# A change to a kernel

A Trainium2 kernel in Tile. Each change is traced through the code before it is run; then its result is given, and at the end why.

## The inputs

From the reference program:

~~~python
D_MODEL = 1024
BATCH = 1
SEQ = 1024
DEPTH = 1
GRID_W = 64
CTX_LEN = 256
N_MIXERS = 3
MIX_SHORTCONV = 0
MIX_HYENA = 1
MIX_ATTN = 2
CONV_W = 3
EPS = 1e-6
HY_ORDER = 2
HY_EMB = 33
HY_BANDS = (HY_EMB - 1) // 2
HY_FILTER_HIDDEN = 64
HY_FAST_DECAY = 0.3
HY_SLOW_DECAY = 1.5
HY_TARGET = 1e-2
HEAD_DIM = 128
N_Q_HEADS = D_MODEL // HEAD_DIM
N_KV_HEADS = 2
Q_PER_KV = N_Q_HEADS // N_KV_HEADS
AXIS_DIM = HEAD_DIM // 2
ROPE_THETA = 10000.0
Q_BLOCK = 128
N_EXPERTS = 16
EC_CAPACITY_FACTOR = 2
D_EXPERT = D_MODEL
CHUNK = 64
D_MLSTM = D_MODEL // 2
D_POOL = D_MODEL - D_MLSTM
N_HEADS = 4
HEAD_DIM_2 = D_MLSTM // N_HEADS
CONV_WIDTH = 4
POOL_WINDOWS = (2, 4, 8, 16)
N_POOL_GROUPS = len(POOL_WINDOWS)
POOL_GROUP_DIM = D_POOL // N_POOL_GROUPS
N_EXPERT_GROUPS = 4
EXPERTS_PER_GROUP = 8
N_EXPERTS_2 = N_EXPERT_GROUPS * EXPERTS_PER_GROUP
TOP_K = 2
D_EXPERT_2 = D_MODEL // 2
MOE_BLOCK = 128
COL_U = 0
COL_V = COL_U + D_MLSTM
COL_O = COL_V + D_MLSTM
def setup_inputs(seed=0):
    out = dict(first_inputs(seed))
    for name, value in second_inputs(seed + 1).items():
        if name != "x":
            out[name + "_2"] = value
    return out
def setup_inputs(seed=0):
    import zlib
    import numpy as np
    out = dict(_drawn_inputs(seed))
    spreads = {}
    factors = {'conv_b_2': 2.721,
     'b_igate_2': 64.0,
     'mlstm_norm_g_2': 4.834,
     'b_pool_2': 2.708,
     'b_router_group_2': 12.265,
     'b_router_expert_2': 4.507,
     'final_g_2': 7.713}
    for name, (base, spread) in spreads.items():
        noise = np.random.default_rng([zlib.crc32(name.encode()), seed]).standard_normal(out[name].shape)
        drawn = base * np.exp(spread * noise) if base else spread * noise
        out[name] = jnp.asarray(drawn.astype(out[name].dtype))
    for name, factor in factors.items():
        out[name] = (out[name] * factor).astype(out[name].dtype)
    return out
~~~

## The kernel

This version passes the check below. Parts that the changes do not touch are left out, as marked.

~~~python
from collections import deque
from contextlib import ExitStack
import concourse.bass as bass
import concourse.bass_isa as bass_isa
import concourse.tile as tile
from concourse import mybir
from concourse.masks import make_identity
from concourse._compat import with_exitstack
DependencyInfo, DependencyClass, DependencyReason = mybir.DependencyInfo, mybir.DependencyClass, mybir.DependencyReason
F32 = mybir.dt.float32
F32R = mybir.dt.float32r
BF16 = mybir.dt.bfloat16
I32 = mybir.dt.int32
U32 = mybir.dt.uint32
AF = mybir.ActivationFunctionType
OP = mybir.AluOpType
AX = mybir.AxisListType
P = 128
T = 1024
D = 1024
NT = T // P
KC = D // P
EPS = 1e-6
BIG = 1e30
N_EXP1 = 16
N_GRP, N_PER = 4, 8
N_EXP2 = N_GRP * N_PER
CAP = 128
N_FIRST = 3
PAIRS_AT = (5, 10, 15, 20)
HALF_AT = (26, 27, 28, 29, 30, 31)
QUARTER_AT = (6,7,11,12,16,17,21,22,25,24)
WHOLE_AT = tuple(s for s in range(N_FIRST, N_EXP2) if s not in PAIRS_AT + HALF_AT + QUARTER_AT)
KINDS = [(0, 256)]
for n, m in ((PAIRS_AT, 128), (WHOLE_AT, 64), (HALF_AT, 32), (QUARTER_AT, 128)):
    KINDS.append((KINDS[-1][0] + len(n), m))
SMALL = {**dict.fromkeys(HALF_AT, 64), **dict.fromkeys(QUARTER_AT, 32)}
# ... lines 38 to 43 stand in the diff
class Loader:
    def __init__(self, tc):
        self.tc, self.nc = tc, tc.nc
        self.issued = deque(maxlen=N_FLIGHT)
        self.todo = deque()
        self.ready = deque()
        self.pools = []
        self.held = {}
        self.credit = 1 << 30
    def add_pool(self, pool, n, size):
        self.pools.append([pool, n, size, 0])
    def drop_pools(self):
        del self.pools[2:]
    def queue(self, key, shape, src, only=None):
        self.todo.append((key, shape, src, only))
    def pump(self, credit=None, engine=None):
        if credit is not None:
            self.credit = credit
        while self.todo and self.credit:
            only = self.todo[0][3]
            p = next((p for i, p in enumerate(self.pools) if p[3] < p[1] and (only in (None, p[0]) or only == "behind" and i > 1)), None)
            if p is None:
                return
            self.credit -= 1
            key, shape, src, _ = self.todo.popleft()
            n = 1
            for s in shape[1:]:
                n *= s
            assert n <= p[2]
            t = p[0].tile([P, p[2]], F32, tag="raw", name="raw")
            v = t[:, :n]
            if len(shape) == 3:
                v = v.rearrange("p (a b) -> p a b", a=shape[1])
            ins = (engine or self.nc.sync).dma_start(v, src() if callable(src) else src).ins
            if len(self.issued) == N_FLIGHT:
                self.tc.add_manual_dep(ins, self.issued[0].name, DependencyInfo(DependencyClass.Sync, DependencyReason.DATA),
                                       reason="few loads in flight")
            self.issued.append(ins)
            p[3] += 1
            self.ready.append((key, v, p))
    def is_ready(self, key):
        return any(r[0] == key for r in self.ready)
    def take(self, key):
        i, (_, v, p) = next((i, r) for i, r in enumerate(self.ready) if r[0] == key)
        del self.ready[i]
        self.held[key] = p
        return v
    def done(self, key, keep=False):
        p = self.held.pop(key)
        if not keep:
            p[3] -= 1
            self.pump()
    def give_back(self, pool, n):
        next(p for p in self.pools if p[0] is pool)[3] -= n
        self.pump()
@with_exitstack
def kernel_body(ctx, tc, a, out):
    nc = tc.nc
    PSUM = bass.MemoryType.PSUM
    const = ctx.enter_context(tc.tile_pool(name="const", bufs=1))
    dram = ctx.enter_context(tc.tile_pool(name="dram", bufs=1, space=bass.MemoryType.DRAM))
    rawA = ctx.enter_context(tc.tile_pool(name="rawA", bufs=2))
    rawS = ctx.enter_context(tc.tile_pool(name="rawS", bufs=2))
    ctx.enter_context(tc.manual_schedule())
    def sub_pool(stack, name, bufs=1, side=None):
        return stack.enter_context(tc.tile_pool(name=name, bufs=bufs, reuse_waits="tile", side=side))
    banks = {}
    def psum_pools(stack, **bufs):
        for name, n in bufs.items():
            banks[name] = stack.enter_context(tc.tile_pool(name=f"ps_{name}", bufs=n, space=PSUM, reuse_waits="tile"))
    def mm_ps(kind="mm"):
        return banks[kind].tile([P, 2, 512], F32, tag=kind, name=kind)
    def aux_ps(n=512, kind="aux"):
        return banks[kind].tile([P, n], F32, tag=kind, name=kind)
    def keep_warm(n):
        ps = mm_ps()
        for _ in range(n):
            nc.tensor.matmul(ps[:, 0], C["onesB"], C["onesB"][:, None, :].to_broadcast([P, 4, P]), start=True, stop=True)
    def use_ln_exp():
        nc.scalar.preload_act_table_set("natural_log_exp_and_others")
# ... lines 124 to 160 left out
    C = {}
    def routing_consts():
        def tl(name, shape, dt=F32):
            C[name] = const.tile(shape, dt, name=name)
            return C[name]
        def iota(t, n, base=0, mult=0):
            nc.gpsimd.iota(t, pattern=[[1, n]], base=base, channel_multiplier=mult, allow_small_or_imprecise_dtypes=True)
        io = tl("io", [P, P])
        iota(io, P)
        nc.gpsimd.iota(tl("pcol", [P, 1]), pattern=[[0, 1]], base=0, channel_multiplier=1, allow_small_or_imprecise_dtypes=True)
        before = tl("before", [P, P])
        nc.gpsimd.affine_select(before, ones, pattern=[[1, P]], compare_op=OP.is_gt, fill=0.0, base=0, channel_multiplier=-1)
        nc.gpsimd.tensor_copy(tl("beforeB", [P, P], BF16), before)
        nc.gpsimd.tensor_copy(tl("onesB", [P, P], BF16), ones)
        same = tl("same", [P, P])
# ... lines 176 to 178 left out
        nc.vector.tensor_scalar(same, d, 0.0, None, op0=OP.is_equal)
# ... lines 180 to 189 left out
        ps = aux_ps()
        nc.tensor.transpose(ps[:, :16], c8, ident[:16, :16])
        nc.vector.tensor_copy(ccol, ps[:, :16])
    def turned_rows(pool, srcs):
        n = 8 * len(srcs)
        rows = pool.tile([n, P], F32, name="rows")
        for i, src in enumerate(srcs):
            nc.scalar.dma_start(rows[i * 8:i * 8 + 8], src.rearrange("(k p) -> k p", p=P))
        ps = aux_ps()
        nc.tensor.transpose(ps[:, :n], rows, ident[:n, :n])
# ... lines 200 to 266 left out
        for tt in tts:
# ... lines 268 to 277 left out
        ps = aux_ps()
# ... lines 279 to 281 left out
    def first_units(hls, ps, hT, ready, n=2):
# ... lines 283 to 285 left out
        for i, (k, half) in enumerate(steps):
# ... lines 287 to 290 left out
    def proj_half(ps, hl, hT, half, n=P):
# ... lines 292 to 294 left out
        ps = mm_ps()
# ... lines 296 to 305 left out
    def mix_out(stack, b, y, parts, wo0, w_key, resid, g_row, mods, router, n_log, L, after_wo0, bias=None, ready=lambda tt: None, beside=lambda tt: None):
# ... lines 307 to 321 left out
        def constants():
            nc.vector.scalar_tensor_tensor(arow, arow, 1.0, tmp, op0=OP.add, op1=OP.mult)
            nc.vector.scalar_tensor_tensor(mcol[:, 0], mcol[:, 0], 1.0, mcol[:, 1], op0=OP.add, op1=OP.mult)
            nc.vector.tensor_tensor(rsc, router, mcol[:, 0, :, None].to_broadcast([P, KC, n_log]), op=OP.mult)
            nc.gpsimd.tensor_copy(shb, mcol[:, 2, :, None].to_broadcast([P, KC, P]))
# ... lines 327 to 333 left out
        def turn(tt):
            xr = xrs.pop(tt)
            ps = mm_ps()
            xTs[tt] = pool.tile([P, KC, P], F32, tag="h2T", name="xT", bufs=2)
# ... lines 338 to 341 left out
        def logits(tt):
            xT = xTs.pop(tt)
            o = lg[:, tt * n_log:(tt + 1) * n_log]
            for k in range(KC):
                nc.tensor.matmul(o, xT[:, k], rsc[:, k], start=k == 0, stop=k == KC - 1)
# ... lines 347 to 364 left out
        for tt in range(NT):
# ... lines 366 to 369 left out
            def add_half(h, ps):
# ... lines 371 to 373 left out
                nc.scalar.activation(t1[:, c], xr[:, c], AF.Square, scale=float(D) ** -0.5, accum_out=ss[:, h:h + 1])
# ... lines 375 to 418 left out
    class Experts:
        def __init__(self, pool, xpool, src, acc, g_row, fdim, n_x, wide=1):
            self.pool, self.xpool, self.src, self.acc, self.g_row, self.fdim = pool, xpool, src, acc, g_row, fdim
            self.n_x, self.wide = n_x, wide
# ... lines 423 to 425 left out
        def tile(self, tag, shape, bufs, dt=F32):
            pool = self.xpool if tag in ("xg", "xT", "hid") else self.pool
            return pool.tile([P] + shape, dt, tag=tag, name=tag, bufs=bufs)
        def gather(self, idx, m=P):
            x = self.tile("xg", [D], self.n_x)
            nc.gpsimd.indirect_dma_start(out=x[:m], out_offset=None, in_=self.src,
                                         in_offset=bass.IndirectOffsetOnAxis(ap=idx[:m], axis=0),
                                         bounds_check=T - 1, oob_is_err=False)
            return x
        def scatter(self, y, idx, m=P):
            nc.gpsimd.indirect_dma_start(out=self.acc, out_offset=bass.IndirectOffsetOnAxis(ap=idx[:m], axis=0),
                                         in_=y[:m], in_offset=None, compute_op=OP.add,
                                         bounds_check=T - 1, oob_is_err=False)
        def block(self, x, k, tag):
            q = 2048 // (D if tag == "hT" else self.fdim)
            return x.rearrange("t (c p q) -> t c q p", p=P, q=q)[:, k // q, k % q]
        def transposed(self, x, n, tag):
            t = self.tile(tag, [2, n, P], self.wide, F32R)
# ... lines 444 to 450 left out
        def transposed_few(self, x, n, tag, m):
# ... lines 452 to 454 left out
            t = self.tile(tag, [2, n, P], self.wide)[:, 0, :, :m]
# ... lines 456 to 459 left out
        def product_few(self, sT, ws, ps, k, last):
            m = sT.shape[2]
            split = P // 2 // m
            for i, w in enumerate(ws):
                at = i * (P // 2) + k % split * m
                nc.tensor.matmul(ps[at:at + m], sT[:, k], w, start=k < split, stop=k > last - split)
        def few_sums(self, ps, m, outs):
            if m == P // 2:
                for i, o in enumerate(outs):
# ... lines 469 to 471 left out
            t = self.tile("whole", [512], 1)
            for at in (P // 2, 0):
                nc.scalar.copy(t[at:at + m], ps[at + m:at + 2 * m])
            for i in (1, 0):
                at = i * (P // 2)
                nc.vector.tensor_tensor(t[at:at + m] if outs[i] is None else outs[i], ps[at:at + m], t[at:at + m], op=OP.add)
            return t[:m]
        def product(self, sT, hl, ps, ks, last):
            for i, k in enumerate(ks):
                mm3(ps, sT[:, 0, k], sT[:, 1, k], hl[:, 0, i], hl[:, 1, i], k == 0, k == last)
    def chunks(e, wg, wu, wd, fdim):
        b = {}
        for kind, w, kdim, n in (("g", wg, D, fdim), ("u", wu, D, fdim), ("d", wd, fdim, D)):
# ... lines 485 to 487 left out
    def run_experts(hlp, blocks, route):
        n = len(blocks)
        units = []
        for i, kind in unit_order(n):
            units += [(i, kind, c) for c in blocks[i][kind]] if kind in "gud" else [(i, kind, None)]
        todo = deque((u[2][0], part) for u in units if u[2] is not None and not blocks[u[0]].get("small") for part in range(N_PARTS))
        hls, raws = deque(), {}
        def ahead(lo=nc.vector):
            if todo and (todo[0][1] or ld.is_ready(todo[0][0])):
                key, part = todo.popleft()
                if part == 0:
                    raws[key] = ld.take(key)
                raw = raws[key]
                raw = raw[:, part].rearrange("p (h f) -> p h f", h=2) if raw.shape[2] == D else raw[:, part * KP:(part + 1) * KP]
                hl = hlp.tile([P, 2, KP, 512], F32R, tag="hl", name="hl")
                split(hl, raw, lo)
                if part == N_PARTS - 1:
                    ld.done(key)
                hls.append(hl)
        def gather_next():
            if subs:
                s = subs.popleft()
                if "before" in s:
                    s["before"]()
                s["x"] = ex.gather(s["src"], s.get("m", P))
        def take_x(i):
            if i < n:
                for s in blocks[i]["subs"]:
                    s["xT"] = ex.turned(s, "x", KC, "xT")
                for _ in blocks[i]["subs"]:
                    gather_next()
        def meanwhile():
            for _ in range(N_PARTS):
                ahead(nc.gpsimd)
        ex, late = route(meanwhile)
        fd = ex.fdim
        subs = deque(s for b in blocks for s in b["subs"])
        for _ in range(ex.n_x):
            gather_next()
        ld.pump(1 << 30, nc.gpsimd)
        if ex.pool is not None:
            ex.row()
        while len(hls) < 2 * N_PARTS and len(hls) < N_SPLIT:
            ahead(nc.gpsimd)
        next(late, None)
        take_x(0)
        ps, gate_raw = None, None
        def few(i, kind, c):
            nonlocal ps, gate_raw
            s = blocks[i]["subs"][0]
            m = s["m"]
            key, _, ci, n_ch, _ = c
            raw = ld.take(key)
            if key[2] == "g":
                gate_raw = key, raw
                if ci == 0:
                    ps = mm_ps()[:, 0]
                return
            if kind == "u":
                for b in range(4):
                    ex.product_few(s["xT"], (raw[:, b], gate_raw[1][:, b]), ps, ci * 4 + b, 7)
                ld.done(gate_raw[0])
            else:
                if ci == 0:
                    ps = mm_ps()[:, 0]
                for b in range(2):
                    ex.product_few(s["hT"], [raw[:, b, h * 512:(h + 1) * 512] for h in range(2)], ps, ci * 2 + b, 3)
            ld.done(key)
            for _ in range(N_PARTS):
                if len(hls) < N_SPLIT:
                    ahead()
            if ci < n_ch - 1:
                return
            if kind == "u":
                s["hid"] = hid = ex.tile("hid", [fd], ex.wide)[:m]
                if m == P // 2:
                    nc.scalar.activation(hid, ps[m:], AF.Silu)
                    nc.vector.tensor_tensor(hid, ps[:m], hid, op=OP.mult)
                else:
                    up = ex.few_sums(ps, m, (None, hid))
                    nc.scalar.activation(hid, hid, AF.Silu)
# ... lines 569 to 574 stand in the diff
                s["keep"](upper, s, 1)
                return
            y = ex.tile("yo", [D], ex.wide)
            if m == P // 2:
                ex.few_sums(ps, m, (None, y[:m, 512:]))
                nc.vector.scalar_tensor_tensor(y[:m, :512], ps[:m], s["gate"][:m], ex.grow[:m, :512], op0=OP.mult, op1=OP.mult)
                nc.vector.scalar_tensor_tensor(y[:m, 512:], y[:m, 512:], s["gate"][:m], ex.grow[:m, 512:], op0=OP.mult, op1=OP.mult)
            else:
                ex.few_sums(ps, m, (y[:m, :512], y[:m, 512:]))
                nc.vector.scalar_tensor_tensor(y[:m], y[:m], s["gate"][:m], ex.grow[:m], op0=OP.mult, op1=OP.mult)
            ex.scatter(y, s["idx"], m)
            if "after" in s:
                s["after"]()
        for n_unit, (i, kind, c) in enumerate(units):
            if n_unit:
                next(late, None)
            bl = blocks[min(i, n - 1)]["subs"]
            if kind == "xT":
                take_x(i)
                continue
            if kind == "hT":
                for s in bl:
                    s["hT"] = ex.turned(s, "hid", fd // P, "hT")
                continue
            if blocks[i].get("small"):
                few(i, kind, c)
                continue
            _, _, ci, n_ch, width = c
            kgs = (fd if kind == "d" else D) // P
            if ci == 0:
                if width == D:
                    ps = [mm_ps() for _ in bl]
                else:
                    two = mm_ps()
                    ps = [two[:, j:j + 1] for j in range(len(bl))]
            for part in range(N_PARTS):
                if len(hls) < N_SPLIT:
                    ahead()
                hl = hls.popleft()
                for j, s in enumerate(bl):
                    sT = s["hT" if kind == "d" else "xT"]
                    if width == D:
                        for h in range(2):
                            ex.product(sT, hl[:, :, h:h + 1], ps[j][:, h], [ci * 2 + part], kgs - 1)
                    else:
                        ex.product(sT, hl, ps[j][:, 0], range(ci * 4 + part * KP, ci * 4 + (part + 1) * KP), kgs - 1)
            if ci < n_ch - 1:
                continue
            for j, s in enumerate(bl):
                p = ps[j].rearrange("p a b -> p (a b)")
                if kind == "g":
                    s["hid"] = ex.tile("hid", [fd], ex.wide)
                    nc.scalar.activation(s["hid"], p, AF.Silu)
                elif kind == "u":
                    nc.vector.tensor_tensor(s["hid"], p, s["hid"], op=OP.mult)
                else:
                    y = ex.tile("yo", [D], ex.wide)
                    nc.vector.scalar_tensor_tensor(y, p, s["gate"], ex.grow, op0=OP.mult, op1=OP.mult)
                    ex.scatter(y, s["idx"])
                    if "after" in s:
                        s["after"]()
    def unit_order(n):
        for i in range(n + 1):
            if i < n:
                yield from ((i, "g"), (i, "u"), (i + 1, "xT"))
            if i > 0:
                yield i - 1, "d"
            if i < n:
                yield i, "hT"
    def chunk_src(w, c, n):
        rows = slice(c * P * 2048 // n, (c + 1) * P * 2048 // n)
        if not isinstance(w, tuple):
            return w[rows, :].rearrange("(p k) f -> p k f", p=P)
        _, w3, i = w
        def src():
            if i not in dyn_ids:
                dyn_ids[i] = nc.values_load(slot_row[0][0:1, i:i + 1], engines=(mybir.EngineType.SP,),
                                            min_val=0, max_val=N_EXP2 - 1)
            return w3[bass.ds(dyn_ids[i], 1), rows, :].rearrange("o (p k) f -> p (o k) f", p=P)
        return src
    dyn_ids, slot_row = {}, {}
    def queue_experts(blocks):
        for i, kind in unit_order(len(blocks)):
            for key, w, c, _, n in blocks[i][kind] if kind in "gud" else ():
# ... lines 659 to 662 left out
    def block1():
# ... lines 664 to 681 left out
        for jp in range(4):
            for jj in ((0, 1) if jp == 0 else (None,)):
                for m, c0 in (("C", D), ("V", 2 * D), ("B", 0)):
# ... lines 685 to 714 left out
        ps = {}
# ... lines 716 to 777 left out
        with ExitStack() as s3:
# ... lines 779 to 787 left out
            for u, (jp, jj, m) in enumerate(units):
# ... lines 789 to 805 left out
                if m == "V":
                    cs = wk.tile([P, T], F32, tag="conv", name="cs", bufs=2)
                    nc.scalar.copy(cs, ps["C"].rearrange("p a b -> p (a b)"))
# ... lines 809 to 820 left out
        blocks = [chunks(e, a["moe_w_gate"][0, e], a["moe_w_up"][0, e], a["moe_w_down"][0, e], D) for e in range(N_EXP1)]
        queue_experts(blocks)
# ... lines 823 to 830 left out
        with ExitStack() as s3:
            more_raw(s3, "rawC1", 7)
            hlp = sub_pool(s3, "xhl1", bufs=N_SPLIT, side="right")
            def route1(meanwhile):
# ... lines 835 to 838 left out
                for e, b in enumerate(blocks):
                    i = picks[:, e, 0:1].bitcast(I32)
                    b["subs"] = [dict(src=i, idx=i, gate=picks[:, e, 1:2])]
                    if e + 1 < N_EXP1:
                        b["subs"][0]["before"] = lambda e=e: fetch(e + 1)
                Q["finish"]()
                return Experts(sub_pool(s3, "xp1"), sub_pool(s3, "xg1"), h_d[0], acc_d[0], mod_d[5:6, :], D, 3), iter(())
            run_experts(hlp, blocks, route1)
        sw.close()
        ld.drop_pools()
    def route_tokens(pool, lgv, picks, meanwhile):
# ... lines 850 to 856 left out
        V.tensor_tensor(af, lgv, mx[:, :, None].to_broadcast([P, NT, E]), op=OP.subtract)
# ... lines 858 to 860 left out
        V.tensor_tensor(af, af, mx[:, :, None].to_broadcast([P, NT, E]), op=OP.mult)
# ... lines 862 to 868 left out
        ps = aux_ps()
# ... lines 870 to 882 left out
        V.tensor_scalar(lst[:, :, 0].bitcast(I32), ixs, C["tile0f"], None, op0=OP.add)
# ... lines 884 to 908 left out
        ps = aux_ps()
        nc.tensor.matmul(ps[:, 0:1], C["same"][:E, :], thr, start=True, stop=True)
# ... lines 911 to 914 left out
        V.tensor_scalar(cur[1], vals, th, 0.0, op0=OP.is_equal, op1=OP.add, accum_out=eq)
        ps = aux_ps()
        nc.tensor.matmul(ps[:, 0:1], C["same"], gt, start=True, stop=False)
        nc.tensor.matmul(ps[:, 0:1], C["prev"], eq, start=False, stop=True)
        V.tensor_scalar(q, ps[:, 0:1], -1.0, float(CAP), op0=OP.mult, op1=OP.add)
        V.scalar_tensor_tensor(q, q, 0.0, eq, op0=OP.max, op1=OP.min)
        V.tensor_tensor(num, q, gt, op=OP.add)
        ps = aux_ps()
        nc.tensor.matmul(ps[:, 0:1], C["prev"], num, start=True, stop=True)
# ... lines 924 to 926 left out
        ps = aux_ps()
        nc.tensor.matmul(ps[:, 0:P], ones, dg, start=True, stop=True)
        keep_warm(38)
        at = tl([P], "at")
        V.scalar_tensor_tensor(at, C["io"], float(P), ps[:, 0:P], op0=OP.mult, op1=OP.subtract)
        V.scalar_tensor_tensor(at, ps[:, 0:P], C["pcol"], at, op0=OP.is_le, op1=OP.mult)
        sl = tl([E], "sl")
        V.tensor_reduce(sl, at.rearrange("p (t e) -> p e t", t=NT), axis=AX.X, op=OP.max)
        place = const.tile([P, E], I32, name="place")
        V.tensor_scalar(place, sl, C["pcol"], None, op0=OP.add)
# ... lines 937 to 942 left out
    def block2_consts():
# ... lines 944 to 956 left out
        for i, (name, src) in enumerate((("convb", "conv_b_2"), ("mng", "mlstm_norm_g_2"), ("msk", "mlstm_skip_2"),
# ... lines 958 to 968 left out
        for g in range(4):
            nc.gpsimd.tensor_scalar(corr[:, g], C["io"][:, 0:16], 1.0, float(2 << g), op0=OP.add, op1=OP.min)
# ... lines 971 to 988 left out
    class Feature:
        def __init__(self, pool, keys, n_ahead=2, keep=()):
            self.pool, self.units, self.hls, self.n, self.keep = pool, keys, deque(), 0, keep
            for _ in range(n_ahead):
                self.ahead()
        def ahead(self):
# ... lines 995 to 1003 left out
            if not first:
                ld.done(("in2", key, g), (key, g) in self.keep)
# ... lines 1006 to 1008 left out
    def block2(x_src):
# ... lines 1010 to 1019 left out
        for tt in range(NT):
# ... lines 1021 to 1056 left out
        bufs = [late.tile([P, T + 16], F32, name=f"late{i}") for i in range(2)]
# ... lines 1058 to 1107 left out
        with ExitStack() as s3:
            psum_pools(s3, half=2, p=2, aux=2)
            ft = Feature(sub_pool(s3, "hlo", bufs=2), [("p", g // 2, g % 2) for g in (3, 2, 1, 0)]
                         + [("o", h // 2, h % 2) for h in range(4)], keep=(("p", 0), ("p", 1)))
# ... lines 1112 to 1147 left out
                ps = aux_ps(kind="half")
                proj_half(ps, hl, hT, half)
                cols = slice(half * 512, (half + 1) * 512)
                if u < 4:
                    nc.scalar.copy(y[:, 7 - u, cols], ps)
                else:
                    so = sigma[u // 2 - 2][:, u % 2, cols]
                    nc.scalar.activation(so, ps, AF.Exp, scale=-1.0)
                    if u < NT - 2:
                        jobs += [recip(so[:, i * 256:(i + 1) * 256]) for i in range(2)]
                if odd:
                    ft.ahead()
                    if u < 4:
                        jobs.append(pooling(3 - u))
                    if u in (1, 3):
                        sigma.append(rawS.tile([P, 2048], F32, tag="raw", name="sigma").rearrange("p (h t) -> p h t", h=2))
                    ml.scores(u)
                    ml.weights(u + 1)
                    ml.skip(u - 1)
                else:
                    ml.project(u)
                    ml.out(u - 2)
                    if u == NT - 1:
                        wo_half(hT[1], "out2", 0, (1,), nc.gpsimd)
                    ml.mix(u - 1)
                    if u == NT - 1:
                        wo_half(hT[1], "out2", 0, (0,))
                more_jobs(2 if slot < NT else 3)
            assert not jobs
            ml.out(NT - 2)
        sv.close()
        psum_pools(ps_stack, mm=3, aux=2)
        def late_mix(tt):
            if tt == NT - 4:
                ml.mix(NT - 1, "mm")
                ml.skip(NT - 1)
            if tt == NT - 2:
                ml.out(NT - 1)
        def ready_tile(tt):
            c = slice(tt * P, (tt + 1) * P)
            for _ in recip(sigma[1][:, :, c]):
                pass
            for i in range(2):
                v = y[:, 2 * i:2 * i + 2, c]
                nc.vector.tensor_tensor(v, v, sigma[i][:, :, c], op=OP.mult)
            if tt == NT - 1:
                ld.give_back(rawS, 2)
        s2.close()
        ws = a["w_expert_gate_2"][0], a["w_expert_up_2"][0], a["w_expert_down_2"][0]
        blocks = [chunks(s, *[w[N_EXP2 - N_FIRST + s] if s < N_FIRST else ("dyn", w, s) for w in ws], 512)
                  for s in range(N_EXP2)]
        for s, b in enumerate(blocks):
            b["small"] = s in SMALL
            if b["small"]:
                b["u"] = [c for both in zip(b["g"], b["u"]) for c in both]
                b["g"] = []
        queue_experts(blocks)
        keep_first_rings(2)
        s4 = ctx.enter_context(ExitStack())
        def after_wo0():
            sw.close()
            Q["stack"].close()
            more_raw(s4, "rawB2", 5)
        with ExitStack() as s3:
            mix_out(s3, 1, y, (slice(4, 8), slice(0, 4)), hT[1], "out2", x_src, mod_d[8:9, :],
                    (mod_d[10], a["norm2_g_2"][0], mod_d[9]), rw, NL, L, after_wo0, rb, ready_tile, late_mix)
        s1.close()
        with ExitStack() as s3:
            more_raw(s4, "rawC2", 5, 3)
            hlp = sub_pool(s4, "xhl2", bufs=N_SPLIT, side="right")
            def route2(meanwhile):
                sl = s3.enter_context(ExitStack())
                r = route_groups(sub_pool(sl, "rtl2", side="right"), sub_pool(s0, "rt2"), L, meanwhile)
                slot_row[0] = r["row"]
                ex_n_x = 2
                s0.close()
                for s, b in enumerate(blocks):
                    cols = [s] + ([N_EXP2 + PAIRS_AT.index(s)] if s in PAIRS_AT else [])
                    b["subs"] = [dict(src=r["src"][:, c:c + 1], idx=r["idx"][:, c:c + 1], gate=r["gate"][:, c:c + 1]) for c in cols]
                    if b["small"]:
# ... lines 1228 to 1235 stand in the diff
                    yield from r["late"]()
                    yield
                    sl.close()
                    ex.pool = sub_pool(s3, "xp2")
                    ex.row()
                return ex, late()
            lists, xs, fin = [], [], {}
            def load_xs(engine):
# ... lines 1244 to 1251 stand in the diff
                        xs.append(pool.tile([P, 2048], F32, tag="raw", name="raw").rearrange("p (t d) -> p t d", t=2))
# ... lines 1253 to 1271 stand in the diff
            run_experts(hlp, blocks, route2)
            r, ex = lists[0]
            ld.drop_pools()
            s4.close()
            nx = nc.values_load(r["nx"][0:1, 0:1], min_val=0, max_val=N_EXTRA)
            with ExitStack() as s5:
                ep = sub_pool(s5, "ep2")
                hlp = sub_pool(s5, "xhl3", bufs=3)
                ex3 = Experts(ep, ep, h_d[1], acc_d[1], None, 512, 1)
                ex3.grow = ex.grow
                with tc.If(nx > 0):
                    further = extra_lists(ep, r)
                    with tc.For_i(0, nx, 1) as i:
                        extra_block(ex3, ep, hlp, i, further, *ws)
                    load_xs(nc.gpsimd)
            fp = sub_pool(s3, "fin")
            ss = fp.tile([P, NT], F32, name="ss")
            use_ln_exp()
            def add(tt):
                ps = mm_ps()
                x, s = xs[tt // 2][:, tt % 2], ss[:, tt:tt + 1]
                on_pe = tt % 2 == 1
                if on_pe:
# ... lines 1295 to 1302 stand in the diff
                    nc.vector.tensor_tensor(x, x, flat(ps), op=OP.add)
                    sums[tt] = x
                junk = fp.tile([P, D], F32, tag="junk", name="junk", bufs=2)
                nc.scalar.activation(junk, sums[tt], AF.Square, accum_out=s)
                rstd_of(s)
            sums = {}
            add(0)
            add(1)
            for tt in range(NT):
                if tt + 2 < NT:
                    add(tt + 2)
                x, s = xs[tt // 2][:, tt % 2], ss[:, tt:tt + 1]
                nc.vector.scalar_tensor_tensor(x, sums[tt], s, fin["g"], op0=OP.mult, op1=OP.mult)
                nc.sync.dma_start(tok_tile(out[0], tt), x)
    gates_out = []
    def mlstm_gates(pool, keep, ifr, tri):
        ps = aux_ps()
        for c in range(NT):
            nc.tensor.transpose(ps[:, c * 8:(c + 1) * 8], ifr[:, c * P:(c + 1) * P], ident[:8, :8])
        ift = pool.tile([P, NT, 8], F32, name="ift")
        nc.vector.tensor_copy(ift, ps[:, :64].rearrange("p (c h) -> p c h", c=NT))
        fv, iv = ift[:, :, 4:8], ift[:, :, 0:4]
        lf = pool.tile([P, NT, 4], F32, name="lf")
        nc.scalar.activation(lf, fv, AF.Abs)
        nc.scalar.activation(lf, lf, AF.Exp, scale=-1.0)
        nc.scalar.activation(lf, lf, AF.Ln, bias=1.0)
        nc.vector.scalar_tensor_tensor(lf, fv, 0.0, lf, op0=OP.min, op1=OP.subtract)
        lf2 = lf.rearrange("p c h -> p (c h)")
        yield
        pb = aux_ps()
        nc.tensor.matmul(pb[:, 0:32], tri, lf2, start=True, stop=True)
        b = pool.tile([P, 32], F32, name="gb")
        nc.vector.tensor_copy(b, pb[:, 0:32])
        z = keep.tile([P, 32], F32, name="gz")
        nc.vector.tensor_tensor(z.rearrange("p (c h) -> p c h", c=NT), iv, b.rearrange("p (c h) -> p c h", c=NT), op=OP.subtract)
        yield
        pz = aux_ps()
        nc.tensor.transpose(pz[:32, :P], z, ident)
        cm = [pool.tile([32, 64 + P], F32, name=f"cm{i}") for i in range(2)]
        for t in cm:
            nc.gpsimd.memset(t[:, 0:64], -3.0e38)
        nc.vector.tensor_copy(cm[0][:, 64:], pz[:32, :P])
        for i in range(7):
            s = 1 << i
            src, dst = cm[i % 2], cm[(i + 1) % 2]
            nc.vector.tensor_tensor(dst[:, 64:], src[:, 64:], src[:, 64 - s:64 - s + P], op=OP.max)
        cmx = cm[1]
        yield
        pr = aux_ps()
        nc.tensor.matmul(pr[0:1, 0:32], cmx[:, 64 + P - 1:64 + P], ident[:32, :32], start=True, stop=True)
        nc.tensor.matmul(pr[0:1, 32:64], ones[:, 0:1], lf2, start=True, stop=True)
        rows = pool.tile([1, 64], F32, name="grows")
        nc.vector.tensor_copy(rows, pr[0:1, 0:64])
        mg = pool.tile([1, 2, 36], F32, name="mg")
        nc.vector.memset(mg[:, 0, 0:4], 0.0)
        for c in range(NT):
            s = slice(c * 4, c * 4 + 4)
            nc.vector.tensor_tensor(mg[:, 1, s], mg[:, 0, s], rows[:, s], op=OP.max)
            nc.vector.tensor_tensor(mg[:, 0, c * 4 + 4:c * 4 + 8], mg[:, 1, s], rows[:, 32 + c * 4:36 + c * 4], op=OP.add)
        yield
        pm = aux_ps()
        nc.tensor.matmul(pm[:32, 0:1], mg[0:1, 0, 0:32], ones[0:1, 0:1], start=True, stop=True)
        mcol = pool.tile([32, 1], F32, name="mcol")
        nc.vector.tensor_copy(mcol, pm[:32, 0:1])
        G = pool.tile([32, P], F32, name="G")
        nc.vector.tensor_scalar(G, cmx[:, 64:], mcol, None, op0=OP.max)
        g_d = dram.tile([32, P], F32, name="g_d")
        nc.sync.dma_start(g_d, G)
        yield
        pg = aux_ps()
        nc.tensor.transpose(pg[:, 0:32], G, ident[:32, :32])
        for i in range(2):
            nc.tensor.matmul(pg[:, 32 + i * 32:64 + i * 32], ones[0:1, :], mg[0:1, i, 0:32], start=True, stop=True)
        gs = pool.tile([P, 96], F32, name="gs")
        nc.vector.tensor_copy(gs, pg[:, :96])
        Gt, mb, gl = gs[:, 0:32], gs[:, 32:64], gs[:, 64:96]
        ex = keep.tile([P, 4, 32], F32, name="gex")
        nc.vector.tensor_tensor(ex[:, 0], mb, Gt, op=OP.subtract)
        nc.vector.tensor_tensor(ex[:, 1], z, gl, op=OP.subtract)
        nc.vector.tensor_tensor(ex[:, 2], mb, gl, op=OP.subtract)
# ... lines 1383 to 1385 left out
    class Mlstm:
# ... lines 1387 to 1392 left out
        def tile(self, name, n, bufs=1, last=False):
            return self.late[name] if last else self.pool.tile([P, 4, n], F32, tag=name, name=name, bufs=bufs)
# ... lines 1395 to 1405 left out
        def project(self, c):
# ... lines 1407 to 1410 left out
            for i in range(3):
# ... lines 1412 to 1417 left out
                if i == 0:
                    nc.scalar.activation(t, pv, AF.Copy, scale=float(P) ** -0.5)
# ... lines 1420 to 1426 left out
            nc.vector.tensor_tensor(vw, self.vt[c], self.gt["w"][:, c * 4:c * 4 + 4, None].to_broadcast([P, 4, P + 1]), op=OP.mult)
# ... lines 1428 to 1443 left out
        def mix(self, c, bank="p"):
# ... lines 1445 to 1478 left out
            nc.vector.tensor_tensor(d["hs"], hn[:, :, 0:P], rr[:, :, None].to_broadcast([P, 4, P]), op=OP.mult)
# ... lines 1480 to 1494 left out
    def routing2_consts(pool):
        G, E, io, pcol = nc.gpsimd, N_EXP2, C["io"], C["pcol"]
        for name, n, p in (("desc", N_GRP, P), ("order", E, E), ("base", 1, E)):
            C[name] = pool.tile([p, n], F32, name=name)
        order = C["order"]
        G.tensor_scalar(C["desc"], io[:, 0:N_GRP], -1.0, float(N_GRP), op0=OP.mult, op1=OP.add)
        turn = {s: i for i, s in enumerate(PAIRS_AT + WHOLE_AT + HALF_AT + QUARTER_AT)}
        for s in range(N_FIRST, E):
            if turn[s] != turn.get(s - 1, E) + 1:
                G.tensor_scalar(order[:, s:], io[:E, s:E], float(turn[s] - s), None, op0=OP.add)
        G.tensor_scalar(order[:, 0:N_FIRST], io[:E, 0:N_FIRST], float(E - N_FIRST), None, op0=OP.add)
        base = C["base"]
# ... lines 1507 to 1509 left out
    def route_groups(late, pool, lgv, meanwhile):
        V, G = nc.vector, nc.gpsimd
# ... lines 1512 to 1516 left out
        def bc(ap, shape):
            return ap.to_broadcast([P] + shape)
        io, pcol = C["io"], C["pcol"]
# ... lines 1520 to 1527 left out
        desc, order, base = (C[n] for n in ("desc", "order", "base"))
# ... lines 1529 to 1531 left out
        G.tensor_scalar(over, io[:E, 0:8], float(P), 0.5, op0=OP.mult, op1=OP.add)
        tok = tl([NT], "tok")
        G.tensor_scalar(tok, io[:, 0:NT], float(P), 1.0, op0=OP.mult, op1=OP.add)
# ... lines 1535 to 1538 left out
        V.tensor_tensor(goh, gl, bc(gm[:, :, None], [NT, N_GRP]), op=OP.is_equal)
        V.tensor_tensor(goh, goh, bc(desc[:, None, :], [NT, N_GRP]), op=OP.mult)
        V.tensor_reduce(f, goh, axis=AX.X, op=OP.max)
        V.tensor_tensor(goh, bc(desc[:, None, :], [NT, N_GRP]), bc(f[:, :, None], [NT, N_GRP]), op=OP.is_equal)
# ... lines 1543 to 1555 left out
        V.tensor_tensor(M, bc(io[:, None, None, 0:E], [2, NT, E]), bc(ei[:, :, :, None], [2, NT, E]), op=OP.is_equal)
# ... lines 1557 to 1563 left out
        nc.tensor.matmul(pr[:, 0, 0:(NT + 1) * E], C["beforeB"], Mb.rearrange("p t e -> p (t e)"), start=True, stop=False)
        for t in range(NT):
            nc.tensor.matmul(pr[:, 0, (t + 1) * E:(NT + 1) * E].rearrange("p (t e) -> p t e", e=E), C["onesB"],
                             Mb[:, t:t + 1].to_broadcast([P, NT - t, E]), start=False, stop=t == NT - 1)
        for t in range(NT):
            nc.tensor.matmul(pc[:E, 0, 0:1], Mb[:, t], C["onesB"][:, 0:1], start=t == 0, stop=t == NT - 1)
# ... lines 1570 to 1572 left out
        V.tensor_tensor(rk, rkv.to_broadcast([P, 2, NT, E]), M, op=OP.mult)
# ... lines 1574 to 1587 left out
        V.scalar_tensor_tensor(xid, bi, float(E), ei, op0=OP.mult, op1=OP.add)
# ... lines 1589 to 1591 left out
        V.tensor_tensor(Bh, bc(io[:, None, None, 0:2 * E], [2, NT, 2 * E]), bc(xid[:, :, :, None], [2, NT, 2 * E]), op=OP.is_equal)
# ... lines 1593 to 1595 left out
        for k in range(2):
            V.tensor_tensor(A[:, k], bc(io[:, None, :], [NT, P]), bc(ci[:, k, :, None], [NT, P]), op=OP.is_equal)
            if k == 1:
                V.tensor_scalar(dk, pc[:E, 1, 0:E], key, 0.0, op0=OP.is_gt, op1=OP.add, accum_out=pos)
        V.tensor_scalar(sel[:, 0:E], order, pos, None, op0=OP.is_equal)
        V.tensor_scalar(sel[:, E:], io[:E, 0:N_PAIR], pos, None, op0=OP.is_equal)
# ... lines 1602 to 1615 left out
        idx = kp([N_SLOT], "idx2", I32)
        far = late.tile([P, N_SLOT], F32, name="farid")
        V.tensor_scalar(far, pi[:, 0:N_SLOT], 0.5, 8192.0, op0=OP.is_lt, op1=OP.mult)
        V.scalar_tensor_tensor(idx, pi[:, 0:N_SLOT], -1.0, far, op0=OP.add, op1=OP.add)
# ... lines 1620 to 1624 left out
        V.memset(room, float(KINDS[0][1]))
        for (_, m0), (at, m) in zip(KINDS, KINDS[1:]):
            V.tensor_scalar(tmp, pos, at - 0.5, float(m - m0), op0=OP.is_gt, op1=OP.mult)
# ... lines 1628 to 1660 left out
        return dict(idx=idx, src=src, gate=gate, row=row, nx=nx, expert=ei, rank=rank, gates=gk, left=left, late=gates)
    def extra_lists(pool, r):
# ... lines 1663 to 1666 left out
        def bc(ap, shape):
            return ap.to_broadcast([P] + shape)
        io, left = C["io"], r["left"]
        ps = mm_ps()
        nc.tensor.matmul(ps[:E, 0, 0:1], C["before"][:E, :E], left[:, 0:1], start=True, stop=True)
# ... lines 1672 to 1684 left out
        V.tensor_tensor(M, bc(io[:, None, 0:E], [K2, E]), bc(ei[:, :, None], [K2, E]), op=OP.is_equal)
# ... lines 1686 to 1701 left out
        for k in range(2):
            V.tensor_scalar(tok[:, k * NT:(k + 1) * NT], io[:, 0:NT], float(P), 1.0, op0=OP.mult, op1=OP.add)
        V.tensor_scalar(tok, tok, C["pcol"], None, op0=OP.add)
        pe = aux_ps()
        for i in range(K2):
# ... lines 1707 to 1709 left out
            V.tensor_scalar(A, io, col[:, s], None, op0=OP.is_equal)
            V.tensor_scalar(B[:, 0], io[:, 0:N_EXTRA], num[:, s], tok[:, s], op0=OP.is_equal, op1=OP.mult)
            V.tensor_scalar(B[:, 1], io[:, 0:N_EXTRA], num[:, s], gk[:, s], op0=OP.is_equal, op1=OP.mult)
            nc.tensor.matmul(pe[:, 0:2 * N_EXTRA], A, B.rearrange("p a b -> p (a b)"), start=i == 0, stop=i == K2 - 1)
        far, gate, idx = tl([N_EXTRA], "xfar"), tl([N_EXTRA], "xgates"), tl([N_EXTRA], "xids", I32)
        V.tensor_scalar(far, pe[:, 0:N_EXTRA], 0.5, 8192.0, op0=OP.is_lt, op1=OP.mult)
        V.scalar_tensor_tensor(idx, pe[:, 0:N_EXTRA], -1.0, far, op0=OP.add, op1=OP.add)
# ... lines 1717 to 1720 left out
        V.tensor_scalar(ge, io[:E, 0:N_EXTRA], end, None, op0=OP.is_ge)
        nc.tensor.matmul(ps[0:1, 0, 4:4 + N_EXTRA], ones[:E, 0:1], ge, start=True, stop=True)
        row = tl([N_EXTRA], "xrow", I32, p=1)
        V.tensor_scalar(row, ps[0:1, 0, 4:4 + N_EXTRA], float(E - 1), None, op0=OP.min)
        return idx, gate, row
    def extra_block(ex, pool, hlp, i, lists, wg, wu, wd):
        ids, gates, row = lists
        e = nc.values_load(row[0:1, bass.ds(i, 1)], engines=(mybir.EngineType.SP,), min_val=0, max_val=N_EXP2 - 1)
        idx = pool.tile([P, 1], I32, tag="xidx", name="xidx", bufs=1)
        nc.vector.tensor_copy(idx, ids[:, bass.ds(i, 1)])
        gate = pool.tile([P, 1], F32, tag="xgate", name="xgate", bufs=1)
        nc.vector.tensor_copy(gate, gates[:, bass.ds(i, 1)])
        xT = ex.transposed(ex.gather(idx), KC, "xT")
        def load(w, h, kg):
            raw = pool.tile([P, 2048], F32, tag="xraw", name="xraw", bufs=2).rearrange("p (a b) -> p a b", a=4)
            q = 2048 // w.shape[2]
            for i in range(4 // q):
                rows = slice(kg * 512 + i * q * P, kg * 512 + (i + 1) * q * P)
                nc.sync.dma_start(raw[:, i * q:(i + 1) * q], w[bass.ds(e, 1), rows, h * 512:(h + 1) * 512]
# ... lines 1740 to 1744 left out
        for w, ps in ((wg, pg), (wu, pu)):
            for kg in range(2):
                ex.product(xT, load(w, 0, kg), ps[:, 0], range(kg * 4, kg * 4 + 4), 7)
        hid = ex.tile("hid", [512], ex.wide)
# ... lines 1749 to 1753 left out
        y = ex.tile("yo", [D], ex.wide)
        nc.vector.scalar_tensor_tensor(y, pd.rearrange("p a b -> p (a b)"), gate, ex.grow, op0=OP.mult, op1=OP.mult)
        ex.scatter(y, idx)
# ... lines 1757 to 1782 left out
~~~

## The check

Each version is built for the chip and then run in the instruction-level simulator with its race detector on. The run must end, and the outputs must be finite and agree with the reference within bounds. A version can fail by a data race, a semaphore race, a deadlock, NaN or inf, wrong values, a read of memory that it has not written, or a refusal by the build. The simulator fills memory that was never written with NaN and refuses most reads of bytes that still belong to an earlier tile. Tile gives a tile its slot at its first write; tiles of one tag take their slots in the order in which the code first writes them, while other ready work may be reordered; a deadlock over slots is found when the kernel is built.

## Change 1, to the kernel above

~~~diff
--- before.py
+++ after.py
@@ -38,6 +38,7 @@
 N_PAIR = len(PAIRS_AT)
 N_SLOT = N_EXP2 + N_PAIR
 N_EXTRA = 32
+N_KEPT = 2
 N_FLIGHT = 4
 N_PARTS, N_SPLIT = 2, 5
 KP = 4 // N_PARTS
@@ -569,6 +570,7 @@
                     nc.vector.tensor_tensor(hid, up, hid, op=OP.mult)
                 return
             if "keep" in s:
+                s["begin"]()
                 upper = ex.tile("whole", [512], 1)[:m]
                 ex.few_sums(ps, m, (None, upper))
                 s["keep"](ps[:m], s, 0)
@@ -1228,8 +1230,8 @@
                         b["subs"][0]["m"] = SMALL[s]
                 for sub in [sub for b in blocks for sub in b["subs"]][ex_n_x:]:
                     sub["src"] = sub["idx"]
-                blocks[-1]["subs"][0]["keep"] = keep_rows
-                blocks[-2]["subs"][-1]["after"] = load_sums
+                for b in blocks[-N_KEPT:]:
+                    b["subs"][0].update(begin=load_sums, keep=keep_rows)
                 ex = Experts(None, sub_pool(s3, "xg2"), h_d[1], acc_d[1], mod_d[11:12, :], 512, ex_n_x, wide=2)
                 lists.append((r, ex))
                 def late():
@@ -1244,8 +1246,9 @@
                 for tt in range(NT):
                     engine.dma_start(xs[tt // 2][:, tt % 2], tok_tile(acc_d[1], tt))
             def load_sums():
-                ex, sub = lists[0][1], blocks[-1]["subs"][0]
-                m = sub["m"]
+                if xs:
+                    return
+                ex = lists[0][1]
                 assert not ld.todo and all(p[3] == 0 for p in ld.pools[:2])
                 for pool in (rawA, rawS):
                     for _ in range(2):
@@ -1253,19 +1256,23 @@
                 load_xs(nc.sync)
                 fin["g"] = ex.tile("xg", [D], ex.n_x)
                 nc.scalar.dma_start(fin["g"], bcast_row(a["final_g_2"], D))
-                both = ex.tile("xT", [2, D], ex.wide, F32R)
-                rows, at = both[:2 * m, 0], both[:2 * m, 1]
-                d = ex.tile("whole", [ex.fdim], 1)[:2 * m, :NT + 1]
-                for i in range(2):
-                    nc.vector.tensor_copy(d[i * m:(i + 1) * m, NT:], sub["idx"][:m])
-                nc.vector.tensor_scalar(d[:, :NT], C["io"][:2 * m, 0:NT], -float(P), d[:, NT:], op0=OP.mult, op1=OP.add)
-                nc.vector.tensor_tensor(at.rearrange("p (t c) -> p t c", t=NT), C["io"][:2 * m, None, :].to_broadcast([2 * m, NT, P]),
-                                        d[:, :NT, None].to_broadcast([2 * m, NT, P]), op=OP.is_equal)
-                fin["rows"], fin["at"], fin["y"] = rows, at, ex.tile("yo", [D], ex.wide)
+                for b in blocks[-N_KEPT:]:
+                    sub = b["subs"][0]
+                    m = sub["m"]
+                    both = ex.tile("xT", [2, D], ex.wide, F32R)
+                    sub["rows"], sub["at"] = rows, at = both[:2 * m, 0], both[:2 * m, 1]
+                    d = ex.tile("whole", [ex.fdim], 1)[:2 * m, :NT + 1]
+                    for i in range(2):
+                        nc.vector.tensor_copy(d[i * m:(i + 1) * m, NT:], sub["idx"][:m])
+                    nc.vector.tensor_scalar(d[:, :NT], C["io"][:2 * m, 0:NT], -float(P), d[:, NT:], op0=OP.mult, op1=OP.add)
+                    nc.vector.tensor_tensor(at.rearrange("p (t c) -> p t c", t=NT), C["io"][:2 * m, None, :].to_broadcast([2 * m, NT, P]),
+                                            d[:, :NT, None].to_broadcast([2 * m, NT, P]), op=OP.is_equal)
             def keep_rows(ps, s, h):
-                m, rows = s["m"], fin["rows"]
+                if h == 0:
+                    s["y"] = lists[0][1].tile("yo", [D], 2)
+                m, rows = s["m"], s["rows"]
                 c = slice(h * 512, (h + 1) * 512)
-                y = fin["y"][:m, c]
+                y = s["y"][:m, c]
                 nc.vector.scalar_tensor_tensor(y, ps[:m], s["gate"][:m], lists[0][1].grow[:m, c], op0=OP.mult, op1=OP.mult)
                 nc.scalar.copy(rows[:m, c], y)
                 nc.vector.tensor_tensor(rows[m:, c], y, rows[:m, c].bitcast(F32), op=OP.subtract)
@@ -1295,8 +1302,10 @@
                     for h in range(2):
                         nc.tensor.matmul(ps[:, h], ident, x[:, h * 512:(h + 1) * 512], start=True, stop=False)
                 for h in range(2):
-                    nc.tensor.matmul(ps[:, h], fin["at"][:, tt * P:(tt + 1) * P], fin["rows"][:, h * 512:(h + 1) * 512],
-                                     start=not on_pe, stop=True)
+                    for i, b in enumerate(blocks[-N_KEPT:]):
+                        sub = b["subs"][0]
+                        nc.tensor.matmul(ps[:, h], sub["at"][:, tt * P:(tt + 1) * P], sub["rows"][:, h * 512:(h + 1) * 512],
+                                         start=not on_pe and i == 0, stop=i == N_KEPT - 1)
                 if on_pe:
                     sums[tt] = flat(ps)
                 else:
~~~

### Trace

1. Hunks in order.
   - `N_KEPT = 2` is a new module constant.
   - In `few`, `s["begin"]()` now precedes the `upper` tile of a kept block.
   - In `route2`, block 31's `keep` and block 30's `after` give way to `begin=load_sums, keep=keep_rows` on `blocks[-2:]`.
   - `load_sums` gains an early return on `xs` and loops over two blocks. It takes two `xT` tiles and two `whole` tiles, and stores `rows` and `at` in each sub.
   - `keep_rows` takes a `yo` tile at `h == 0` and uses `s["rows"]`.
   - `add` runs two `at`/`rows` matmuls per `ps[:, h]` instead of one.

2. Which blocks, and how large? `N_EXP2` is 4*8 = 32, so `blocks[-2:]` is 30 and 31. Both are in `HALF_AT = (26, ..., 31)`, so `m = 64` and `2 * m = 128`. Neither is in `PAIRS_AT`, so each has one sub and `b["subs"][0]` is the whole list. Both are small, so they pass through `few`, the only reader of `"keep"`.

3. Names. `few` uses `s = blocks[i]["subs"][0]`, the same dict that `load_sums` fills with `rows` and `at` and that `add` reads later. `load_sums` and `keep_rows` are closures defined before `run_experts(hlp, blocks, route2)` calls `route2`. `lists.append((r, ex))` runs inside `route2`, so `lists[0][1]` exists. `fin["rows"]`, `fin["at"]` and `fin["y"]` have lost their writers; the printed readers in `keep_rows` and `add` were changed with them.

4. Unit order by hand from `unit_order(32)`.
   - i=30: u30, xT31, d29, hT30.
   - i=31: u31, xT32 (nothing, since `i < n` is false), d30, hT31.
   - i=32: d31.

   Block 3 is not kept, and block 26 has no `keep` either, so it scatters. Block 29 still scatters in d29.

5. Does the assertion `not ld.todo and all(p[3] == 0 for p in ld.pools[:2])` still hold? Formerly `load_sums` ran through `s["after"]()` at the end of d30's last chunk. Now it runs at the start of the same tail. In `few`, `ld.done(key)` and the `ahead` calls precede both points, and nothing between them touches the loader: the skipped lines are `few_sums`, two vector operations and a scatter. The counts and `todo` are equal at both points. The d31 chunks stay where they were.

6. Are the sums in `xs` complete? `load_xs(nc.sync)` reads `acc_d[1]` after block 29's scatter in program order, and Tile tracks that dependence through DRAM. The dropped scatter of block 30 must come back elsewhere: it comes through `sub["at"]` and `sub["rows"]` in `add`. Block 31 calls `begin` again, and `if xs: return` stops it, since four tiles were appended. Without extra rows, each contribution appears once. With `nx > 0`, `extra_block` scatters and `load_xs(nc.gpsimd)` reloads `xs`, which still lacks blocks 30 and 31, so they are added once there too.

7. The `xT` slots: `wide=2`, hence two. The sequence is xT30, xT31, both30, both31. both30 takes the slot of xT30, read last in u30. both31 takes the slot of xT31, read last in u31. Both u units precede d30 in the code. Could vector's write of `at` for 31 wait on something that waits on vector? It waits for PE's u31 matmuls, whose inputs come from xT31 and loaded weights, produced earlier. The `hid` of 31 was also written in u31, before. No later `xT` tile is taken from this pool, as `ex3` uses `ep`. The two tiles may live to the end. No cycle arises.

   Shape: `[2, D]` is 2048 elements, the same as `[2, 8, 128]`; no bytes are added.

8. The `whole` tag has one slot. Trip 30: `d` is written by two copies and a `tensor_scalar`, then read by the `is_equal`. Trip 31: the new `d` must wait until that `is_equal` ends, and it is earlier on the same engine. Then upper30 is written after the second `is_equal`, and read by `s["keep"](upper, s, 1)`. In d31, `begin` returns at once and upper31 follows upper30's last reader. Taking `upper` before `begin` would have put its life across `d`, but the call stands above the `tile` line, and the slot is given at first write anyway. For m = 64 `few_sums` takes the first branch, whose body is left out; the ordinary half blocks call it with `(None, ...)` too.

9. The `yo` tag: `tile("yo", [D], 2)` matches `ex.wide` of 2. y30 waits for scatter 28, y31 for scatter 29; both scatters were issued earlier. Is y taken before use at `h == 1`? `few` calls `h = 0` first, so `s["y"]` exists. Each y half is written by `scalar_tensor_tensor` before `nc.scalar.copy` reads it.

10. Are all bytes read in `add` written? `rows[:64, c]` is written by ScalarE and `rows[64:, c]` by VectorE for c = 0..511 and 512..1023, for each sub. `at` covers 8*128 = 1024 columns on 128 partitions; `d[:, NT:]` is filled on 0-63 and 64-127, so `d[:, :NT]` is full. `sub["idx"]` was ready for block 30's former scatter. Indices at or above 1024 match no column, which replaces the bounds check of the dropped scatter.

11. Operands: `y - rows[:m]` has both SBUF inputs starting at partition 0, one quadrant, so the hazard in the Trainium skill's VectorE page does not arise. The tensors in the second `is_equal` also start at partition 0.

12. The accumulation. For tt = 0 (not `on_pe`): bank h gets i=0 with `start=True`, i=1 with `start=False, stop=True`. For tt = 1: identity with `start=True` on both halves, then i=0 and i=1 with `start=False`. tt = 7 behaves as 1. `ps[:, 0]` and `ps[:, 1]` are 512 fp32 each, one 2 KiB bank each, so a start in one half clears no bits of the other; the Trainium skill's PSUM page gives the zero region as that single bank. No second group is open in a bank. Values: hi plus lo for both blocks, each selected by a 0/1 row.

13. Engines in `load_sums`. `fin["g"]` takes an `xg` slot whose reader was a transpose finished before u31. The sync queue holds `load_xs` behind already issued weight loads, since `todo` is empty. The raw slots of `rawA` and `rawS` wait for weight matmuls up to d30, which are earlier on PE. d30's PSUM tile is read after vector's extra work; PE goes on to hT31, and d31 needs another of the three `mm` buffers. That costs delay only.

14. Weighing. No step produced a fault. The riskiest new access is the write of both31 into xT31's slot during d30; it closes on `yield from ((i, "g"), (i, "u"), (i + 1, "xT"))`, which puts u31 before `yield i - 1, "d"`. The remaining risk lies in left-out lines such as `few_sums`' half branch. The forecast is that the version passes.

Verdict before the run: it passes the check (chance of passing: 88 in 100).

### Result

The version passed the check. It also gave the right result on a Trainium2 chip.

## Why change 1 passed

A near version deadlocked:

~~~text
DeadlockException: Deadlock detected!
Tile whole_15563 (needed by I-15564, InstTensorCopy from kernel.py::1263) is waiting for a slot of tag 'whole' (without tag= or offset=, a tile's tag is its name) of pool 'xp2' (bufs=1); all of that tag's slots are held by whole_15546.
If the tiles on a line above must be live at the same time, raise bufs= for their tag or give some of them another tag.
  line 1787, in kernel: with _tile.TileContext(nc) as tc:
~~~

From that version to this one:

~~~diff
--- before.py
+++ after.py
@@ -571,4 +571,5 @@
                 return
             if "keep" in s:
+                s["begin"]()
                 upper = ex.tile("whole", [512], 1)[:m]
                 ex.few_sums(ps, m, (None, upper))
@@ -1231,5 +1232,5 @@
                     sub["src"] = sub["idx"]
                 for b in blocks[-N_KEPT:]:
-                    b["subs"][0]["keep"] = keep_rows
+                    b["subs"][0].update(begin=load_sums, keep=keep_rows)
                 ex = Experts(None, sub_pool(s3, "xg2"), h_d[1], acc_d[1], mod_d[11:12, :], 512, ex_n_x, wide=2)
                 lists.append((r, ex))
@@ -1246,4 +1247,6 @@
                     engine.dma_start(xs[tt // 2][:, tt % 2], tok_tile(acc_d[1], tt))
             def load_sums():
+                if xs:
+                    return
                 ex = lists[0][1]
                 assert not ld.todo and all(p[3] == 0 for p in ld.pools[:2])
@@ -1266,6 +1269,4 @@
                                             d[:, :NT, None].to_broadcast([2 * m, NT, P]), op=OP.is_equal)
             def keep_rows(ps, s, h):
-                if not xs:
-                    load_sums()
                 if h == 0:
                     s["y"] = lists[0][1].tile("yo", [D], 2)
~~~

The easiest place to break was the one-slot tag `whole`. Besides `t` in `few_sums`, below the branch for `m == P // 2`, it is used for `d` in `load_sums` (twice) and for `upper` in `few`. In d30, `s["begin"]()` stands above `upper = ex.tile("whole", [512], 1)[:m]`. Both `d` tiles are therefore written, and last read by their `is_equal`, before `few_sums` first writes `upper`. In d31, `if xs: return` takes no further `d`.

In the near version `load_sums()` was called inside `keep_rows`, after `few_sums` had filled `upper` and before `s["keep"](upper, s, 1)` read it. The first `d` needed the only slot, while `upper` could be released only after a read that the code issues later. The message shows this: `whole_15563`, needed by an `InstTensorCopy`, waits while `whole_15546` holds the slot of `xp2` (bufs=1). That the holder is block 30's `upper` is likely; the message names no variable.

The original kernel was safe because `load_sums` ran as block 30's `after`, before block 31's `upper`.

The other risks also close: `xT` and `yo` have two slots each, and in `add` each PSUM bank gets one `start` before its remaining matmuls accumulate. The near version gave no program; the passing one was right on the chip.

The trace in hindsight. Step 8 decided it: it ran the `whole` slot through both trips and named the order, "the call stands above the `tile` line", which is exactly what the near version lacked. One clause of step 8 is false: a `tile` line above `begin` would not by itself have put the life of `upper` across `d`, since the slot is given at the first write, in `few_sums`, as the end of the same sentence says. Step 8 left `few_sums`' half branch unseen, and step 7 leans on `turned`, whose body is not printed. The result settles those doubts for this version: it built without a slot deadlock, and its values agreed with the reference.

To carry over. When a helper that takes tiles of a one-slot tag is moved or called lazily, check whether any tile of that tag has already been written at the call and is still to be read after it.
